# A change to a kernel

A Trainium2 kernel in raw Bass. Each change is traced through the code before it is run; then its result is given, and at the end why.

## The inputs

From the reference program:

~~~python
D_MODEL = 1024
BATCH = 1
SEQ = 256
DEPTH = 4
N_MIXERS = 3
EXPAND = 2
D_INNER = EXPAND * D_MODEL
CONF_KERNEL = 31
SHORT_KERNEL = 3
FOX_HEADS = 16
FOX_HEAD_DIM = D_INNER // FOX_HEADS
Q_BLOCK = 128
NORM_EPS = 1e-6
N_A = (DEPTH + 2) // 3
N_B = (DEPTH + 1) // 3
N_C = DEPTH // 3
DEPTH_2 = 1
HEAD_DIM = 64
REL_BUCKETS = 32
REL_MAX_DIST = 2048
A_HEADS = 8
A_IDX_HEADS = 4
A_IDX_DIM = 64
A_TOPK_MAX = 256
B_HEADS = 8
B_KV_HEADS = 2
B_GROUP = B_HEADS // B_KV_HEADS
B_CMP_LEN = 32
B_CMP_STRIDE = 16
B_SEL_LEN = 64
B_SEL_TOPK_MAX = 16
B_WINDOW = 512
B_Q_BLOCK = 64
C_GROUPS = ((128, 1), (512, 4), (2048, 16))
C_HEADS_PER_GROUP = 4
C_HEADS = C_HEADS_PER_GROUP * len(C_GROUPS)
C_PAD = 2048
REL_HEADS = A_HEADS + B_HEADS + C_HEADS
D_FF = ((8 * D_MODEL + 3 * 256 - 1) // (3 * 256)) * 256
IN_TOTAL = sum(IN_SIZES)
_gather_rows = jax.vmap(lambda a, i: a[i])
_drawn_inputs = setup_inputs
def setup_inputs(seed=0):
    out = dict(first_inputs(seed))
    for name, value in second_inputs(seed + 1).items():
        if name != "x":
            out[name + "_2"] = value
    return out
def setup_inputs(seed=0):
    import zlib
    import numpy as np
    out = dict(_drawn_inputs(seed))
    spreads = {}
    factors = {'a_conv_b': 3.17,
     'a_ln_b': 5.69,
     'b_q_norm': 3.242,
     'b_k_norm': 3.532,
     'qk_norm_g_2': 2.785}
    for name, (base, spread) in spreads.items():
        noise = np.random.default_rng([zlib.crc32(name.encode()), seed]).standard_normal(out[name].shape)
        drawn = base * np.exp(spread * noise) if base else spread * noise
        out[name] = jnp.asarray(drawn.astype(out[name].dtype))
    for name, factor in factors.items():
        out[name] = (out[name] * factor).astype(out[name].dtype)
    return out
~~~

## The kernel

This version passes the check below. Parts that the changes do not touch are left out, as marked.

~~~python
from contextlib import ExitStack
import numpy as np
import concourse.bass as bass
from concourse import mybir
F32 = mybir.dt.float32
F32R = mybir.dt.float32r
ALU = mybir.AluOpType
ACT = mybir.ActivationFunctionType
AX = mybir.AxisListType.X
P = 128
S = 256
TB = S // P
# ... lines 13 to 24 left out
HD = 64
# ... lines 26 to 51 left out
def constants():
# ... lines 53 to 61 left out
    for tb in range(TB):
# ... lines 63 to 78 left out
def program(nc, t, out):
    ctx = ExitStack()
    with ctx:
# ... lines 82 to 88 left out
        def sem(name):
            return ctx.enter_context(nc.semaphore(name))
# ... lines 91 to 114 left out
        vb_flat = sb("vb", TB * E)
        vb = vb_flat[:, :].rearrange("p (b n) -> p b n", b=TB)
# ... lines 117 to 138 left out
        xnat = yb[:, 0:8, :].rearrange("p k t -> p (k t)").rearrange("p (b d) -> p b d", b=TB)
# ... lines 140 to 147 left out
        bank = [ctx.enter_context(nc.psum_tensor(f"bank{i}", [P, 512], F32)) for i in range(8)]
# ... lines 149 to 161 left out
        gate_s = small[:, 16:16 + TB * 24].rearrange("p (b n) -> p b n", b=TB)
# ... lines 163 to 181 left out
        set_done = sem("set_done")
# ... lines 183 to 185 left out
        set_dve = sem("set_dve")
# ... lines 187 to 199 left out
        out_stored = sem("out_stored")
# ... lines 201 to 283 left out
        def hi_to(act, h_last):
            while hi_at[0] <= min(h_last, len(halves) - 1):
# ... lines 286 to 294 left out
                nc.scalar.copy(piece(whi, h)[:, :, 0:n], src).then_inc(hi_done, 1)
# ... lines 296 to 354 left out
        def evicted(kind, h):
            return (f_ev, 2 * FOX_PAIRS.index((kind, h // 4)) + 2)
# ... lines 357 to 442 left out
        def raw_low(dve, ph, g):
            for k in (2 * g, 2 * g + 1):
                dve.wait_ge(rh_done, KD * RAW.index(ph) + k + 1)
# ... lines 446 to 449 left out
        def gain_copy(act):
            act.wait_ge(set_done, 5)
            nc.scalar.copy(cols[:, 0:16], bank[4][:, 0:16]).then_inc(rows_copied, 1)
        def early_rows_copy(act):
            act.wait_ge(set_done, 6)
            nc.scalar.copy(cols[:, 88:184], bank[5][:, 0:96]).then_inc(rows_copied, 1)
            act.wait_ge(set_done, 7)
            nc.scalar.copy(convw[:, 0:496], bank[6][:, 0:496]).then_inc(rows_copied, 1)
        def late_rows_copy(act):
            act.wait_ge(set_done, 8)
            nc.scalar.copy(cols[:, 16:88], bank[6][:, 16:88])
            nc.scalar.copy(cols[:, 184:232], bank[6][:, 184:232]).then_inc(rows_copied, 1)
            act.wait_ge(set_done, 9)
            nc.scalar.copy(convw[:, 496:992], bank[3][:, 0:496]).then_inc(rows_copied, 1)
# ... lines 464 to 467 left out
        def tables_copy(act, vs):
            for v in vs:
                act.wait_ge(tab_done, v + 1)
                nc.scalar.copy(tabs[0:TABLES[v][1], v, :], bank[(2, 7)[v % 2]][0:TABLES[v][1], 0:TABLE]).then_inc(tab_copied, 1)
        def early_rows(pe):
            pe.wait_ge(early_rows_loaded, 16 * 7)
            nc.tensor.transpose(bank[5][:, 0:96], rows[0:96, 1, :], ident[0:96, 0:96]).then_inc(set_done, 1)
            for i in range(4):
                mm = nc.tensor.transpose(bank[6][:, 124 * i:124 * i + 124], rows[0:124, 3 + i, :], ident[0:124, 0:124])
            mm.then_inc(set_done, 1)
        def late_rows(pe):
# ... lines 479 to 481 left out
            nc.tensor.transpose(bank[6][:, 184:232], rows[0:48, 2, :], ident[0:48, 0:48]).then_inc(set_done, 1)
            for i in range(4):
                mm = nc.tensor.transpose(bank[3][:, 124 * i:124 * i + 124], rows[0:124, 7 + i, :], ident[0:124, 0:124])
            mm.then_inc(set_done, 1)
# ... lines 486 to 519 left out
        def norm_high(act, ph, g, u):
# ... lines 521 to 527 left out
            nc.scalar.copy(xh[:, 2 * g:2 * g + 2, :], sqb[:, 2 * g:2 * g + 2, :]).then_inc(xh_done, 1)
        def norm_low(dve, ph, g):
            dve.wait_ge(xh_done, 4 * RESPLIT.index(ph) + g + 1)
# ... lines 531 to 554 left out
        def proj_raw(pe, g, u, ph, opens=False, ends=False):
            b = f_bank if g is None else take_bank(pe, g)
            for a, h in enumerate(hs(u)):
# ... lines 558 to 560 left out
                for k in range(KD):
                    if opens and a == 0:
                        pe.wait_ge(rl_done, KD * RAW.index(ph) + k + 1)
# ... lines 564 to 578 left out
        def proj_T(pe, g, u, first=False, ph=0, at=None):
            b = at if at is not None else take_bank(pe, g)
            for a, h in enumerate(hs(u)):
# ... lines 582 to 587 left out
                for k in range(KD):
                    if first and a == 0 and is_split(h):
                        pe.wait_ge(xn_done, 4 * RESPLIT.index(ph) + k // 2 + 1)
# ... lines 591 to 599 left out
        def proj_N(pe, g, u):
# ... lines 601 to 603 left out
            for tb in range(TB):
# ... lines 605 to 706 left out
        def y_high(act, m, dst):
            act.wait_ge(y_raw, m + 1)
            nc.scalar.copy(dst, yr[:, m % 3, :]).then_inc(y_hid, 1)
        def y_low(dve, m, hi, dst):
            dve.wait_ge(y_hid, m + 1)
            nc.vector.tensor_tensor(dst, yr[:, m % 3, :], hi.bitcast(F32), ALU.subtract).then_inc(y_split, 1)
# ... lines 713 to 1060 left out
        def tr_pe(pe, A, j):
            for i, part in enumerate(A.jobs[j]["parts"]):
# ... lines 1063 to 1066 left out
                if part.get("cmp"):
                    for tb in range(TB):
# ... lines 1069 to 1073 left out
        def pt_act(act, A, j):
            for i, part in enumerate(A.jobs[j]["parts"]):
# ... lines 1076 to 1079 left out
                nc.scalar.copy(PT[0:rows_, p % 6, 0:w], bank[4 + p % 2][0:rows_, 0:w]).then_inc(A.pt_copied, 1)
# ... lines 1081 to 1107 left out
        c_cols = small[:, 176:176 + TB * FH]
# ... lines 1109 to 1136 left out
        def fox_act(act, n):
# ... lines 1138 to 1152 left out
            def high(stage):
                act.wait_ge(f_rr, stage + 1)
                nc.scalar.copy(rr_hl[stage][0:FH, :], rr[0:FH, :]).then_inc(f_hi, 1)
            for G in range(4):
                for i, u in enumerate(n["qk"][G]):
# ... lines 1158 to 1167 left out
                    if (G, i) == (1, 1):
                        act.wait_ge(f_ct, 1)
                        nc.scalar.copy(c_cols, bank[6][:, 0:TB * FH]).then_inc(f_cols, 1)
# ... lines 1171 to 1184 left out
            def evict(j):
# ... lines 1186 to 1189 left out
                for b in range(2):
# ... lines 1191 to 1193 left out
                    else:
                        nc.scalar.copy(vb[:, b, i * 4 * P:(i + 1) * 4 * P], bank[b][:, :]).then_inc(f_ev, 1)
# ... lines 1196 to 1214 left out
        def fox_dve(dve, n):
# ... lines 1216 to 1237 left out
            for G in range(4):
# ... lines 1239 to 1260 left out
                for b in range(4):
                    tile_ready(dve, n, G, b)
                    h = G // 2 * 8 + 2 * b
                    src, dst = bank[b][:, :].rearrange("p (r t) -> p r t", t=S), qk[:, h:h + 2, G % 2, :]
                    if G == 0:
                        nc.vector.tensor_tensor(dst, src, rr_both(), ALU.mult).then_inc(f_raw, 1)
                    else:
                        nc.vector.tensor_copy(dst, src).then_inc(f_raw, 1)
# ... lines 1269 to 1294 left out
        def fox_pe(pe, n):
# ... lines 1296 to 1330 left out
            def v_half(k0, h):
                split_ready(pe, h)
                wh, wl = piece(whi, h), piece(wlo, h)
                for kk in range(2):
                    k = k0 + kk
                    for tb in range(TB):
# ... lines 1337 to 1357 left out
            for G in range(4):
                for k in range(KD):
# ... lines 1360 to 1363 left out
                    if (G, k) == (1, 0):
                        pe.wait_ge(f_c, 4)
                        for tb in range(TB):
# ... lines 1367 to 1407 left out
        def cmp_weights(act, i):
            w0 = t["nsa_cmp_w_2"][0]
            dst = cwv if i == 2 else cwk[:, :, i * HD:(i + 1) * HD]
            act.dma_start(dst, w0[i // 2].rearrange("(l q) d e -> (q d) l e", q=2)).then_inc(cmpw_loaded, 16)
        def short_act(act, n):
            rms_act(act, n["ph"])
            for c in range(KE):
# ... lines 1415 to 1419 left out
                if c >= 2:
                    group_done(act, u)
                    wait(act, c_cu, c - 1)
                    nc.scalar.copy(ccg[:, c % 2, :], bank[g % 2][:, S:2 * S]).then_inc(c_cg, 1)
# ... lines 1424 to 1498 left out
        vflat = vb_flat[:, 0:TB * 1116].rearrange("p (b n) -> p b n", b=TB)
        rest = vb_flat[:, TB * 1116:TB * E]
# ... lines 1501 to 1564 left out
        def mix_copy(act, n, f):
# ... lines 1566 to 1568 left out
            nc.scalar.copy(mixt(2 * f), bank[g % 2][:, :].rearrange("p (a t) -> p a t", t=S)).then_inc(m_mix, 1)
        def o_high(act, j):
            ts = HI_AT.get(j, ())
            if ts:
                act.wait_ge(AM.o_done, ts[-1] + 1)
                y0 = Y_AT[ts[0]]
                nc.scalar.copy(y_hi[:, y0:y0 + len(ts), :], oT[:, ts[0]:ts[-1] + 1, :]).then_inc(oh_done, 1)
        def o_low(dve, j):
            ts = LO_AT.get(j, ())
            if ts:
                dve.wait_ge(oh_done, list(LO_AT).index(j) + 1)
# ... lines 1580 to 1590 left out
        def mixers_act(act, n):
            rms_act(act, n["ph"])
            def spread_rows():
                for at, qs in ((sel_early, EARLY), (sel_late, LATE)):
                    pairs = ident[0:32, 2 * qs[0]:2 * qs[-1] + 2].unsqueeze(2).to_broadcast((32, 2 * len(qs), HD))
                    nc.scalar.copy(at.rearrange("p (g e) -> p g e", e=HD), pairs).then_inc(m_hi, 1)
# ... lines 1597 to 1608 left out
            for i, (kind, g, u) in enumerate(n["in"]):
# ... lines 1610 to 1619 left out
                if kind == "raw":
# ... lines 1621 to 1627 left out
                    elif i >= 4:
                        nc.scalar.copy(slot, b[:, :]).then_inc(m_raw, 1)
                elif kind == "keys":
                    src = b[:, :].rearrange("p (a t) -> p a t", t=S)
                    for g2 in range(B_G):
                        for half in range(2):
                            ins = nc.scalar.copy(qk[64 * half:64 * half + 64, KS:KW + 1, g2, :], src[64 * g2:64 * g2 + 64, :, :])
# ... lines 1635 to 1638 left out
                elif kind == "nat":
                    wn = units[u][0]
                    src = b[:, :].rearrange("p (b n) -> p b n", b=TB)[:, :, 0:wn]
                    nc.scalar.copy(vflat[:, :, NAT_AT[i]:NAT_AT[i] + wn], src).then_inc(m_raw, 1)
                else:
                    src = b[:, :].rearrange("p (a t) -> p a t", t=S)
                    for q in range(2):
                        for g2 in range(B_G):
                            rows_ = slice(64 * g2, 64 * g2 + 64)
                            nc.scalar.copy(cmp_in[q][0:64, g2, :], src[rows_, q, :])
                            ins = nc.scalar.copy(cmp_in[q][64:P, g2, 0:S - 1], src[rows_, q, 1:S])
# ... lines 1650 to 1655 left out
                if i == 8:
                    act.wait_ge(k_mm, 1)
                    nc.scalar.copy(kraw, bank[4][:, 0:30]).then_inc(k_c, 1)
                    nc.scalar.activation(ksq, bank[4][:, 0:30], ACT.Square).then_inc(k_c, 1)
                    act.wait_ge(k_mm, 2)
                    nc.scalar.copy(vcT[0:64, :], bank[5][0:64, 0:30]).then_inc(k_v, 1)
# ... lines 1662 to 1670 left out
                if i == 16:
                    act.wait_ge(m_rr, 1)
                    nc.scalar.copy(mrr_hi, rr[0:32, :]).then_inc(m_hi, 1)
                if i == 10:
                    for g2 in range(2):
                        act.wait_ge(k_mm, 5)
                        nc.scalar.copy(vcN[:, g2, :], bank[5][0:NCMP, 64 + 64 * g2:128 + 64 * g2]).then_inc(k_v, 1)
# ... lines 1678 to 1707 left out
        def mix_high(act, d2):
            act.wait_ge(mixed, d2 + 1)
            nc.scalar.copy(m_hl[:, 2 * d2:2 * d2 + 2, :], mixt(2 * (8 + d2))).then_inc(mh_done, 1)
# ... lines 1711 to 1714 left out
        def mixers_dve(dve, n):
# ... lines 1716 to 1761 left out
            for tb in range(TB):
# ... lines 1763 to 1768 left out
            for r in range(TOPK // 8):
                for tb in range(TB):
# ... lines 1771 to 1775 left out
                for tb in range(TB):
# ... lines 1777 to 1782 left out
            for tb in range(TB):
# ... lines 1784 to 1917 left out
                    spreads(NU + 2 * f + a)
            def branch(p):
                h, c, ends, tiles = n["br"][p]
                b = br_bank(p)
                if p < 2:
                    pe.wait_ge(AM.ttr_done, 2 * NP)
                elif p < 4:
                    pe.wait_ge(m_mix, 12)
                elif p < 6:
                    pe.wait_ge(AM.pt_copied, NP)
                elif p < 8:
                    pe.wait_ge(AM.o_done, p + 3)
                else:
                    pe.wait_ge(br_used, p - 7)
                pe.wait_ge(ol_done, (1, 3, 7)[p // 4])
                split_ready(pe, h)
                wh, wl = piece(whi, h), piece(wlo, h)
                for a in range(2):
                    cs = slice(c + a * P, c + (a + 1) * P)
                    mm = products(b[:, a * S:(a + 1) * S], [((wh[:, k, cs], wl[:, k, cs]), (y_hi[:, y, :], h_lo[:, l, :]))
                                                            for k, (y, l) in enumerate(tiles)])
                if ends:
                    mm.then_inc(half_done, 1)
            for j in range(NJ + 2):
                if j < NJ:
                    qk_pe(pe, AM, j)
                    for f, a in filler_at(j):
                        mix_half(pe, n, f, a)
                else:
                    branch(j - NJ)
                if 1 <= j <= NJ:
                    tr_pe(pe, AM, j - 1)
                if j >= 2:
                    pv_pe(pe, AM, j - 2)
            for p in range(2, 12):
                branch(p)
            out_pe(pe, n, m_hl, m_hl[:, KD:2 * KD, :], KD, ml_done)
        def ffn_act(act, n):
            rms_act(act, n["ph"])
            for i, (g, u) in enumerate(n["gu"]):
                if i == 2:
                    for r in range(4):
                        norm_high(act, n["ph"], r, u)
                act_ahead(act, u)
                src = bank[g % 2]
                if i < 3:
                    raw_wait(act, n["ph"], i)
                    src = craw[i]
                else:
                    group_done(act, u)
                wait(act, y_raw, n["y0"] + i - 1 if i >= 2 else 0)
                nc.scalar.activation(sg[:, i % 2, :], src[:, 0:S], ACT.Silu).then_inc(h_silu, 1)
                if i >= 1:
                    y_high(act, n["y0"] + i - 1, y_lo[:, i - 1, :])
            y_high(act, n["y0"] + KF - 1, y_lo[:, KF - 1, :])
            out_act_ffn(act, n)
        def ffn_dve(dve, n):
            rms_dve(dve, n["ph"])
            for i, (g, u) in enumerate(n["gu"]):
                if i == 2:
                    for r in range(4):
                        norm_low(dve, n["ph"], r)
                dve_ahead(dve, u)
                src = bank[g % 2]
                if i == 1:
                    norm_dve_all(dve, n["ph"])
                if i < 3:
                    raw_scale(dve, n["ph"], i, g, u, craw[i])
                    src = craw[i]
                dve.wait_ge(h_silu, i + 1)
                nc.vector.tensor_tensor(y_slot(dve, n["y0"] + i), src[:, S:2 * S], sg[:, i % 2, :], ALU.mult).then_inc(y_raw, 1)
                if i >= 1:
                    y_low(dve, n["y0"] + i - 1, y_lo[:, i - 1, :], h_lo[:, i - 1, :])
            y_low(dve, n["y0"] + KF - 1, y_lo[:, KF - 1, :], h_lo[:, KF - 1, :])
            out_dve_ffn(dve, n)
        def ffn_pe(pe, n):
            for i, (g, u) in enumerate(n["gu"]):
                if i < 3:
                    proj_raw(pe, g, u, n["ph"], i == 0, i == 2)
                else:
# ... lines 1998 to 2003 stand in the diff
            def load(dst, src, done):
                sp.dma_start(dst, src).then_inc(done, 16)
            xv = t["x"][0].rearrange("(b p) d -> p b d", p=P)
            flat = t["a_conv_w"].rearrange("j a (k p) -> (j a k) p", p=P)
            def taps_load(i, done):
                load(rows[0:124, 3 + i, :], flat[124 * i:124 * i + 124, :], done)
            def early_load():
                for i, name in enumerate(("a_conv_b", "a_ln_g", "a_ln_b")):
                    load(rows[32 * i:32 * i + 32, 1, :], t[name].rearrange("a (k p) -> (a k) p", p=P), early_rows_loaded)
                for i in range(4):
                    taps_load(i, early_rows_loaded)
            def late_load():
                for name, r, r0, nr in row_src[1:]:
                    load(rows[r0:r0 + nr, r, :], t[name].rearrange("a (k p) -> (a k) p", p=P), late_rows_loaded)
                load(rows[48:49, 0, :], t["b_q_norm"], late_rows_loaded)
                load(rows[49:50, 0, :], t["b_k_norm"], late_rows_loaded)
                for i in range(2):
                    load(rows[50:56, 0, i * HD:(i + 1) * HD], t["qk_norm_g_2"][0], late_rows_loaded)
                load(rows[56:88, 0, :], t["nsa_cmp_pos_2"][0].rearrange("w (l q) d -> (w l) (q d)", q=2), late_rows_loaded)
                load(rows[0:48, 2, :], t["c_conv_w"][0].rearrange("a (k p) -> (a k) p", p=P), late_rows_loaded)
                for i in range(4, 8):
                    taps_load(i, late_rows_loaded)
                load(hot, t["hot"], table_loaded)
                load(small[0:32, 224:224 + HEADS2], t["rel_bias_2"], table_loaded)
                load(cst[:, 2 * P:C_END], t["cst"][:, 2 * P:C_END], rest_loaded)
                load(fb, t["b_f_bias"].rearrange("a h -> h a"), rest_loaded)
            load(cst[:, 0:2 * P], t["cst"][:, 0:2 * P], ident_loaded)
            for i in range(2):
                load(xnat[:, :, i * D // 2:(i + 1) * D // 2], xv[:, :, i * D // 2:(i + 1) * D // 2], x_loaded[i])
            name, r, r0, nr = row_src[0]
            load(rows[r0:r0 + nr, r, :], t[name].rearrange("a (k p) -> (a k) p", p=P), gain_loaded)
            for u, (_, parts) in enumerate(units):
                if u >= RING:
                    h = last(u - RING)
                    if is_split(h):
                        sp.wait_ge(hi_done, n_hi[h])
                        wait(sp, lo_dve, n_dve(h))
                        wait(sp, lo_pool, n_hi[h] - n_dve(h))
                    else:
                        sp.wait_ge(half_done, h + 1)
                if u == 1:
                    early_load()
                if u == 2:
# ... lines 2047 to 2052 stand in the diff
            pool.wait_ge(set_pool, 1)
            nc.gpsimd.memset(small[32:33, 224:224 + HEADS2], 1.0).then_inc(set_pool, 1)
            pool.wait_ge(set_pool, 2)
            conf_pool(pool, conf0)
            lo_pool_to(pool, last(short["out"][-1][2]))
            conf_pool(pool, conf1)
            lo_pool_to(pool, len(halves) - 1)
        @block.tensor
        def _(pe):
            pe.wait_ge(ident_loaded, 16)
            for i in range(4):
                pe.wait_ge(x_loaded[i // 2], 16)
                for a in range(2):
                    for tb in range(TB):
                        k = 2 * i + a
                        mm = nc.tensor.transpose(bank[i][:, a * S + tb * P:a * S + (tb + 1) * P], xnat[:, tb, k * P:(k + 1) * P], ident)
                mm.then_inc(set_done, 1)
            pe.wait_ge(gain_loaded, 16)
            nc.tensor.transpose(bank[4][:, 0:16], rows[0:16, 0, :], ident[0:16, 0:16]).then_inc(set_done, 1)
            conf_pe(pe, conf0)
            fox_pe(pe, fox)
            short_pe(pe, short)
# ... lines 2075 to 2081 stand in the diff
                        k = 2 * i + a
                        mm = nc.tensor.transpose(bank[2 + i][:, a * S + tb * P:a * S + (tb + 1) * P], xT[:, k, tb * P:(tb + 1) * P], ident)
                mm.then_inc(set_done, 1)
        @block.vector
        def _(dve):
            for i in range(4):
                dve.wait_ge(set_done, i + 1)
                nc.vector.tensor_copy(xT[:, 2 * i:2 * i + 2, :], bank[i][:, :].rearrange("p (a t) -> p a t", t=S)).then_inc(x_done, 1)
            conf_dve(dve, conf0)
            fox_dve(dve, fox)
            short_dve(dve, short)
# ... lines 2093 to 2104 stand in the diff
            conf_act(act, conf0)
            fox_act(act, fox)
            short_act(act, short)
# ... lines 2108 to 2118 stand in the diff
        "w_out_2", "w_ffn_in_2", "w_ffn_out_2", "rel_bias_2"]
def kernel(**inputs):
    import numpy as _np
    import concourse.bacc as _bacc
    from concourse import mybir as _mybir
    from concourse.bass_utils import run_bass_kernel_spmd as _run
    nc = _bacc.Bacc("TRN2", target_bir_lowering=False, num_devices=1)
    arrays, args = {}, {}
    cst, hot, sel = constants()
    given = [(name, _np.ascontiguousarray(inputs[name])) for name in _INS] + [("cst", cst), ("hot", hot), ("sel", sel)]
    for name, a in given:
        arrays[f"in_{name}_dram"] = a
        args[name] = nc.dram_tensor(f"in_{name}_dram", a.shape, _mybir.dt.from_np(a.dtype), kind="ExternalInput").ap()
    out = nc.dram_tensor("out_0_dram", (1, S, D), F32, kind="ExternalOutput").ap()
    program(nc, args, out)
    r = _run(nc, [arrays], core_ids=[0])
    return r.results[0]["out_0_dram"]
~~~

## The check

Each version is built for the chip and then run in the instruction-level simulator with its race detector on. The run must end, and the outputs must be finite and agree with the reference within bounds. A version can fail by a data race, a semaphore race, a deadlock, NaN or inf, wrong values, a read of memory that it has not written, or a refusal by the build. The simulator fills memory that was never written with NaN and refuses most reads of bytes that still belong to an earlier tile.

## Change 1, to the kernel above

~~~diff
--- before.py
+++ after.py
@@ -1998,6 +1998,12 @@
                     proj_T(pe, g, u, i == 3, n["ph"])
             out_pe_ffn(pe, n, y_lo, h_lo, KF, y_split, n["y0"])
         row_src = [("a_norm", 0, 0, 16), ("b_norm", 0, 16, 8), ("c_norm", 0, 24, 8), ("norm1_g_2", 0, 32, 8), ("norm2_g_2", 0, 40, 8)]
+        OUT_ORDER = (0, 1, 3, 2)
+        set_act = sem("set_act")
+        def out_src(i, tb):
+            return bank[2 + i][:, :].rearrange("p (a b d) -> p b a d", a=2, b=TB)[:, tb, :, :]
+        def out_dst(i, tb):
+            return xnat[:, :, 2 * i * P:(2 * i + 2) * P].rearrange("p b (a d) -> p b a d", a=2)[:, tb, :, :]
         block = ctx.enter_context(nc.Block())
         @block.sync
         def _(sp):
@@ -2047,6 +2053,11 @@
                     late_load()
                 for nk, at, width, src in parts:
                     sp.dma_start(raw(u, nk)[:, :, at:at + width], src).then_inc(unit_loaded[u % RING], 16)
+            ov = out[0].rearrange("(b p) d -> p b d", p=P)
+            for i, copied, n in ((0, set_act, 2), (1, set_act, 4), (3, set_dve, 2), (2, set_dve, 4)):
+                sp.wait_ge(copied, n)
+                sp.dma_start(ov[:, :, 2 * i * P:(2 * i + 2) * P], xnat[:, :, 2 * i * P:(2 * i + 2) * P]).then_inc(out_stored, 16)
+            sp.wait_ge(out_stored, 64)
         @block.gpsimd
         def _(pool):
             nc.gpsimd.memset(eps, EPS).then_inc(set_pool, 1)
@@ -2075,7 +2086,7 @@
             conf_pe(pe, conf1)
             mixers_pe(pe, mixers)
             ffn_pe(pe, ffn)
-            for i in range(4):
+            for i in OUT_ORDER:
                 pe.wait_ge(x_done, 4 * NPH + i + 1)
                 for a in range(2):
                     for tb in range(TB):
@@ -2093,12 +2104,9 @@
             conf_dve(dve, conf1)
             mixers_dve(dve, mixers)
             ffn_dve(dve, ffn)
-            for i in range(4):
-                dve.wait_ge(set_done, 10 + i)
-                src = bank[2 + i][:, :].rearrange("p (a b d) -> p b a d", a=2, b=TB)
-                dst = xnat[:, :, 2 * i * P:(2 * i + 2) * P].rearrange("p b (a d) -> p b a d", a=2)
-                for tb in range(TB):
-                    nc.vector.tensor_copy(dst[:, tb, :, :], src[:, tb, :, :]).then_inc(set_dve, 1)
+            for i, tb in ((3, 0), (3, 1), (2, 0), (2, 1)):
+                dve.wait_ge(set_done, 10 + OUT_ORDER.index(i))
+                nc.vector.tensor_copy(out_dst(i, tb), out_src(i, tb)).then_inc(set_dve, 1)
         @block.scalar
         def _(act):
             act.wait_ge(set_pool, 1)
@@ -2108,11 +2116,9 @@
             conf_act(act, conf1)
             mixers_act(act, mixers)
             ffn_act(act, ffn)
-            ov = out[0].rearrange("(b p) d -> p b d", p=P)
-            for i in range(4):
-                act.wait_ge(set_dve, 2 * i + 2)
-                act.dma_start(ov[:, :, 2 * i * P:(2 * i + 2) * P], xnat[:, :, 2 * i * P:(2 * i + 2) * P]).then_inc(out_stored, 16)
-            act.wait_ge(out_stored, 64)
+            for i, tb in ((0, 0), (0, 1), (1, 0), (1, 1)):
+                act.wait_ge(set_done, 10 + OUT_ORDER.index(i))
+                nc.scalar.copy(out_dst(i, tb), out_src(i, tb)).then_inc(set_act, 1)
 _INS = ["x", "a_norm", "a_w_in", "a_conv_w", "a_conv_b", "a_ln_g", "a_ln_b", "a_w_out", "b_norm", "b_w_in", "b_f_bias",
         "b_q_norm", "b_k_norm", "b_w_out", "c_norm", "c_w_in", "c_conv_w", "c_w_out", "norm1_g_2", "norm2_g_2",
         "w_in_2", "qk_norm_g_2", "nsa_cmp_pos_2", "nsa_cmp_w_2", "w_branch_a_2", "w_branch_b_2", "w_branch_c_2",
~~~

### Trace

1. The hunks, in order.
- Hunk 1 adds `OUT_ORDER = (0, 1, 3, 2)`, a semaphore `set_act`, and the helpers `out_src` (a view of `bank[2 + i]`) and `out_dst` (a view of `xnat`).
- Hunk 2 puts the four output stores on the sync queue, gated on `set_act` 2 and 4 and `set_dve` 2 and 4, and ends with `sp.wait_ge(out_stored, 64)`.
- Hunk 3 makes TensorE run the final transposes in the order 0, 1, 3, 2. It touches `x_done`, `set_done` and banks 2 to 5.
- Hunk 4 leaves VectorE only i = 3 and 2, four increments of `set_dve`.
- Hunk 5 replaces the ScalarE stores by four `nc.scalar.copy` for i = 0 and 1, four increments of `set_act`.

2. `set_done` counts. The setup gives four transposed groups (1 to 4), the gain (5), `early_rows` (6, 7) and `late_rows` (8, 9). The constants in `gain_copy`, `early_rows_copy` and `late_rows_copy` agree with this, and the old tail began at `10 + i`. The new tail on TensorE:
- trip 1: i = 0, waits `x_done` 4·NPH+1, writes bank 2, `set_done` = 10
- trip 2: i = 1, waits 4·NPH+2, bank 3, 11
- trip 3: i = 3, waits 4·NPH+4, bank 5, 12
- trip 4: i = 2, waits 4·NPH+3, already met, bank 4, 13

The readers wait on `10 + OUT_ORDER.index(i)`: ScalarE 10, 10, 11, 11 for banks 2, 2, 3, 3; VectorE 12, 12, 13, 13 for banks 5, 5, 4, 4. Every increment comes from a TensorE instruction, and the Trainium skill, "TensorE: Matmul & The Clock Gate", states that matmuls start and end in program order, so the increment on the last `mm` covers its group. Each count names the right bank.

3. Does TensorE write a bank earlier than before, while a reader of the FFN output still holds it? Banks 2 and 3 keep their waits. Bank 5 keeps the wait 4·NPH+4; it used to follow bank 4's transposes, which carried only the lower wait 4·NPH+3. Bank 4 now comes after the higher wait. No bank is written under a weaker count than before. Can the higher wait stall? The last `x_done` increments belong to the FFN output code, which stands ahead of the tail loops on both VectorE and ScalarE and so cannot need `set_done` 12. That code is left out.

4. PSUM collisions among the three engines. ScalarE reads bank 2 while TensorE may write 3, 5 or 4, and reads bank 3 while TensorE may write 5 or 4. VectorE reads bank 5 while TensorE may write 4. ScalarE and VectorE never share a bank in the tail: 2 and 3 against 5 and 4. One more pairing: the tail ScalarE read of bank 2 against an earlier VectorE read of bank 2. TensorE's write of that bank sits between them, after the earlier readers by its `x_done` wait and before the copy by `set_done` 10, so the chain orders the pair.

5. Shapes and operands. `out_src(i, tb)` is [128, 2, 128] fp32: column a·256 + tb·128 + d, matching the transposes' `a * S + tb * P`. `out_dst(i, tb)` is `xnat[:, tb, 2iP + a·128 + d]`, also [128, 2, 128]. These are the old `src[:, tb, :, :]` and `dst[:, tb, :, :]`. A ScalarE copy from PSUM to SBUF with a three-dimensional pattern already appears in `mix_copy`. Together the eight copies cover i = 0 to 3 and tb = 0, 1, every column of `xnat`, so the stores read only written bytes.

6. The store waits. `set_act` is new, starts at 0 and is raised only by the four ScalarE copies. Count 2 needs two of them; the Trainium skill, "PSUM — Partial Sum Buffer", gives ScalarE and VectorE strict FIFO queues, so 2 means (0,0) and (0,1), and 4 means all. For `set_dve` the old store waits were `2 * i + 2` starting at 2, which shows no increments before the tail. Now 2 means both copies of i = 3 and 4 adds i = 2, the pairing in `(3, set_dve, 2), (2, set_dve, 4)`. The four stores write disjoint column ranges of `out` and add 16 each; the only wait is for the full 64. The stores follow the unit loads in the sync program, and those loads wait only on `hi_done`, `lo_dve`, `lo_pool` and `half_done` from earlier phases, so no cycle forms.

7. The moved writer of `xnat`. `xnat` is `yb[:, 0:8, :]` flattened: element tb·1024 + column, which is slab k = 4·tb + i of `yb` for the block (i, tb). ScalarE therefore now overwrites slabs 0, 4, 1, 5, and VectorE slabs 3, 7, 2, 6. Previously VectorE wrote all eight at the end of its own stream. Who touched those slabs last, and is ScalarE's first write ordered after it? ScalarE's write follows `set_done` 10, which follows every FFN matmul in TensorE's program order and the wait `x_done` 4·NPH+1. TensorE reads of `yb` are covered by the first. The VectorE work in `ffn_dve` (`y_slot` writes, `y_low`) feeds `y_split`, which `out_pe_ffn` takes as its gate before the output matmuls, so it also precedes `set_done` 10. ScalarE's own `y_high` writes were consumed through `y_hid`, `y_split` and those matmuls.

8. What remains open is VectorE work inside `out_dve_ffn` that comes after the increment to 4·NPH+1. In the old order it stood ahead of all `xnat` writes on the same queue; now it can overlap the ScalarE copy into slabs 0 and 4. It would race only if it reads or writes `yb` slabs 0, 1, 4 or 5. `out_dve_ffn`, `out_act_ffn` and the aliases of `yb` are left out. The printed lines tie `x_done` to writes of `xT`, the buffer the tail transposes read, and show no use of `yb` there.

9. Removed waits. `act.wait_ge(set_dve, 2 * i + 2)` guarded the stores and moved with them. `act.wait_ge(out_stored, 64)` moved to the sync queue, which still holds the program open until the data land, and that wait lies downstream of all eight copies. VectorE lost its waits for 10 and 11, and its first tail wait is now the higher 12. The neighbours on ScalarE are four copies into disjoint slabs, with no read of each other's output. GpSimd has no part in the tail.

10. One extra semaphore is added against the 256 on the core, of which some are reserved; the full list is left out, so the total cannot be formed. No SBUF or PSUM space is added.

11. Weighing. The reordered counts match their banks, the engines keep to separate banks, the stores wait on single-engine counts, and the values copied are unchanged. The printed lines show no fault that is certain. The riskiest new access is ScalarE's first write into `xnat` slab 0, closed by `act.wait_ge(set_done, 10 + OUT_ORDER.index(i))` behind TensorE's `x_done` wait. The possible faults, in order, are a race with late VectorE use of `yb` in unprinted code and a build refusal over semaphores. The version is expected to pass.

Verdict before the run: it passes the check (chance of passing: 83 in 100).

### Result

The version passed the check.

## Why change 1 passed

A near version failed with a data race:

~~~text
PsumBankConflict: PSUM bank conflict (core 0): Activation READ(bank4) and the earlier DVE READ(bank4) both use PSUM bank 4, partitions 0-31, and nothing orders them: the earlier instruction is DVE instruction #2125 and engine Activation is only synchronized with DVE instructions through #2122.
Prior Instruction I-17033 : DVE TensorCopy wait:S[set_done]>=13 out=[dt.float32@wide_59_set+1536:[[9728, 128], [1, 256]]] in=[dt.float32@bank4_set+128:[[512, 128], [256, 2], [1, 128]]]  update:S[set_dve]++1
[cut]
~~~

From that version to this one:

~~~diff
--- before.py
+++ after.py
@@ -2055,8 +2055,6 @@
                     sp.dma_start(raw(u, nk)[:, :, at:at + width], src).then_inc(unit_loaded[u % RING], 16)
             ov = out[0].rearrange("(b p) d -> p b d", p=P)
-            for i, copied, n in ((0, set_act, 2), (1, set_act, 4), (3, set_dve, 2), (2, set_dve, 3)):
+            for i, copied, n in ((0, set_act, 2), (1, set_act, 4), (3, set_dve, 2), (2, set_dve, 4)):
                 sp.wait_ge(copied, n)
-                if i == 2:
-                    sp.wait_ge(set_act, 5)
                 sp.dma_start(ov[:, :, 2 * i * P:(2 * i + 2) * P], xnat[:, :, 2 * i * P:(2 * i + 2) * P]).then_inc(out_stored, 16)
             sp.wait_ge(out_stored, 64)
@@ -2107,5 +2105,5 @@
             mixers_dve(dve, mixers)
             ffn_dve(dve, ffn)
-            for i, tb in ((3, 0), (3, 1), (2, 1)):
+            for i, tb in ((3, 0), (3, 1), (2, 0), (2, 1)):
                 dve.wait_ge(set_done, 10 + OUT_ORDER.index(i))
                 nc.vector.tensor_copy(out_dst(i, tb), out_src(i, tb)).then_inc(set_dve, 1)
@@ -2119,5 +2117,5 @@
             mixers_act(act, mixers)
             ffn_act(act, ffn)
-            for i, tb in ((0, 0), (0, 1), (1, 0), (1, 1), (2, 0)):
+            for i, tb in ((0, 0), (0, 1), (1, 0), (1, 1)):
                 act.wait_ge(set_done, 10 + OUT_ORDER.index(i))
                 nc.scalar.copy(out_dst(i, tb), out_src(i, tb)).then_inc(set_act, 1)
~~~

The easiest place to break is the split of PSUM evacuation between two engines. The two copy lists keep it right. ScalarE runs `((0, 0), (0, 1), (1, 0), (1, 1))`, banks 2 and 3. VectorE runs `((3, 0), (3, 1), (2, 0), (2, 1))`, banks 5 and 4. Each bank has one reader, gated on `10 + OUT_ORDER.index(i)`: 10, 11, 12 and 13 for banks 2, 3, 5 and 4.

The near version gave `(2, 0)` to ScalarE and left `(2, 1)` on VectorE. Both read `bank[2 + 2]` and both wait for `set_done` 13, with no wait of either copy on the other. The message names the VectorE copy: `wait:S[set_done]>=13`, input `bank4_set+128`, which is tb = 1. The Activation instruction is cut; it is likely the `(2, 0)` copy. The columns are disjoint: 128 to 255 and 384 to 511 against 0 to 127 and 256 to 383.

The rule comes from the Trainium skill, "PSUM — Partial Sum Buffer": two engines on one bank × quadrant at once collide, read against read and disjoint columns included, and readers mostly get wrong data. The message agrees with it. Behaviour on the chip: not run.

The trace in hindsight. Step 4 decided it: "ScalarE and VectorE never share a bank in the tail: 2 and 3 against 5 and 4", resting on the counts of step 2. Step 11 ranked the `xnat` write as riskiest; the near version failed on the bank split instead. Step 7's slabs agree with that message: offset 1536 = 1024 + 512, slab 6. Steps 3, 7 and 8, the last pairing of step 4 and step 10 rested on left-out lines. The run settles them for the simulator: no race reported with late VectorE use of `yb`, no stall on `x_done`, no refusal over `set_act`.

To carry over. When PSUM evacuation is divided between ScalarE and VectorE, list the bank each copy reads. Check that no bank × quadrant has readers on both engines with nothing that orders them, since disjoint columns do not separate them.
